# A change to a kernel

A Trainium2 kernel in raw Bass. Each change is traced through the code before it is run; then its result is given, and at the end why.

## The inputs

From the reference program:

~~~python
D_MODEL = 1024
BATCH = 1
SEQ = 512
DEPTH = 2
GRID_W = 64
CTX_LEN = 256
EPS = 1e-6
ROPE_BASE = 10000.0
HEAD_DIM = 64
SWA_HEADS = 6
SWA_KV_HEADS = 2
SWA_WINDOW = 128
SWA_BLOCK = 128
GDN_HEADS = 6
GDN_DK = 64
GDN_DV = 64
GDN_CONV = 5
GDN_CHUNK = 64
MLA_HEADS = 4
MLA_Q_RANK = 192
MLA_KV_RANK = 128
MLA_NOPE = 64
MLA_ROPE = 32
MLA_V = 64
MLA_BLOCK = 128
D_MIX = SWA_HEADS * HEAD_DIM + GDN_HEADS * GDN_DV + MLA_HEADS * MLA_V
GDN_QKV = 2 * GDN_HEADS * GDN_DK + GDN_HEADS * GDN_DV
PROJ_SPLITS = (SWA_HEADS * HEAD_DIM, SWA_KV_HEADS * HEAD_DIM, SWA_KV_HEADS * HEAD_DIM,
               GDN_QKV, GDN_HEADS * GDN_DV, 4 * GDN_HEADS,
               MLA_Q_RANK, MLA_KV_RANK, MLA_ROPE)
D_PROJ = sum(PROJ_SPLITS)
N_EXPERTS = 64
MOE_TOP_K = 8
MOE_GROUPS = 8
MOE_TOPK_GROUPS = 4
D_EXPERT = 256
D_SHARED = 256
ROUTED_SCALE = 2.5
MOE_BLOCK = 128
kernel_name = "hybrid_dit_hymba_swa_gdn_mla_moe"
~~~

The reference program's inputs, by name, type and shape:

~~~text
x: float32 [1, 512, 1024]
c: float32 [1, 1024]
ctx: float32 [1, 256, 1024]
c_ctx: float32 [1024]
ada_w: float32 [2, 1024, 6144]
ada_b: float32 [2, 6144]
mix_norm_pre: float32 [2, 1024]
mix_norm_post: float32 [2, 1024]
ffn_norm_pre: float32 [2, 1024]
ffn_norm_post: float32 [2, 1024]
w_in: float32 [2, 1024, 2552]
w_out: float32 [2, 1024, 1024]
swa_sink: float32 [2, 6]
gdn_conv_w: float32 [2, 5, 1152]
gdn_a_log: float32 [2, 2, 6]
gdn_dt_bias: float32 [2, 2, 6]
gdn_norm_w: float32 [2, 64]
mla_q_norm: float32 [2, 192]
mla_w_uq: float32 [2, 192, 384]
mla_kv_norm: float32 [2, 128]
mla_w_ukv: float32 [2, 128, 512]
router_w: float32 [2, 1024, 64]
router_bias: float32 [2, 64]
expert_w_gate: float32 [2, 64, 1024, 256]
expert_w_up: float32 [2, 64, 1024, 256]
expert_w_down: float32 [2, 64, 256, 1024]
shared_w_gate: float32 [2, 1024, 256]
shared_w_up: float32 [2, 1024, 256]
shared_w_down: float32 [2, 256, 1024]
~~~

## The kernel

This version passes the check below. Parts that the changes do not touch are left out, as marked.

~~~python
import numpy as np
import concourse.bass as bass
from concourse import mybir
from contextlib import ExitStack
F32 = mybir.dt.float32
I32 = mybir.dt.int32
ACT = mybir.ActivationFunctionType
ALU = mybir.AluOpType
AX = mybir.AxisListType
P = 128
D = 1024
DK = D // P
NLAYER = 2
SEQ, CTXN = 512, 256
NLT, NT = SEQ // P, (SEQ + CTXN) // P
NTOK = NT * P
EPS = 1e-6
GRID_W = 64
SWA_H, SWA_KV, HD = 6, 2, 64
GH = 6
MH, MNOPE, MROPE = 4, 64, 32
# ... lines 22 to 27 left out
W_VB = SWA_KV * HD + 4 * GH
# ... lines 29 to 31 left out
GCH = 3 * GH * HD
# ... lines 33 to 45 left out
def shape_constants():
    parts, at = {}, {}
# ... lines 48 to 68 left out
    def rope(dim):
        half = dim // 2
# ... lines 71 to 89 left out
        at[k] = (n, n + v.shape[1])
# ... lines 91 to 96 left out
def small_layout():
    at, n = {}, 0
    for k, w in COLS + ROWS:
        at[k] = (n, n + w)
        n += w
    return at, n
class Chain:
    def __init__(self, eng, sem):
        self.eng, self.sem, self.n = eng, sem, 0
    def __call__(self, ins):
        ins.then_inc(self.sem, 1)
        self.n += 1
        self.eng.wait_ge(self.sem, self.n)
# ... lines 110 to 119 left out
class Arena:
    def __init__(self, tensor, words):
        self.tensor, self.words, self.used = tensor, words, []
    def take(self, stack, name, shape, dt=F32, place=None):
        n = int(np.prod(shape[1:]))
        n += n % 2
        if place is None:
            at = 0
            for a, b in sorted(self.used):
                if a - at >= n:
                    break
                at = max(at, b)
        else:
            at = place
# ... lines 134 to 145 left out
ARENA_WORDS = 53200
# ... lines 147 to 151 left out
def build(nc, A, out):
# ... lines 153 to 163 left out
    with outer:
        arena = Arena(outer.enter_context(nc.sbuf_tensor("arena", [P, ARENA_WORDS], F32)), ARENA_WORDS)
        sbuf = arena.take
        psum = outer.enter_context(nc.psum_tensor("psum", [P, 8, 512], F32))
# ... lines 168 to 173 left out
        def cst(name, a=0, b=None):
            lo, hi = C_AT[name]
            return const[:, lo + a:(lo + b if b is not None else hi)]
        def par(l, name, a=0, b=None):
            lo, hi = S_AT[name]
            return small[:, l, lo + a:(lo + b if b is not None else hi)]
# ... lines 180 to 259 left out
        def make_rows(l, tag, kinds, rows):
            st, S = ExitStack(), Sems(nc, f"rows{tag}{l}")
            n_items = 2 * len(kinds)
            with st:
                col = sbuf(st, "col", [P, len(kinds), 2, DK])
                diag = sbuf(st, "diag", [P, 2, D])
                step, diag_ready, bcast, copied = S("step"), S("diag_ready"), S("bcast"), S("copied")
                with nc.Block() as block:
                    @block.vector
                    def _(dve):
                        ch = Chain(dve, step)
                        for j, (slot, gain, plus) in enumerate(kinds):
                            src = mod[:, l, slot * DK:(slot + 1) * DK, :].rearrange("p k s -> p s k")
# ... lines 273 to 304 left out
        def carve(block):
            at = [0]
# ... lines 307 to 319 left out
        def phase_front(l, nq, vb, featroom, lateroom, X):
# ... lines 321 to 323 left out
            feat, gqT, gkT = early(NT, GCH), early(3, NTOK), early(3, NTOK)
            sqT, skT, mqT, mkT, mv = late(3, NTOK), late(NTOK), late(MH, NTOK), late(MH, NTOK), late(NT, MH, HD)
# ... lines 326 to 336 left out
            with st:
# ... lines 338 to 361 left out
                sq_done, ms_done, rstd, step, h_ready, turned, cols_ready, lo_ready, hi_ready = (
# ... lines 363 to 366 left out
                prod, out_done, set_up, astep = S("prod"), S("out_done"), S("set_up"), S("astep")
# ... lines 368 to 377 left out
                with nc.Block() as block:
# ... lines 379 to 428 left out
                    def _(act):
# ... lines 430 to 434 left out
                        def evict_chan(j, s):
# ... lines 436 to 439 left out
                            nc.scalar.copy(chan[:, j, a:a + w], bank(n, w)).then_inc(out_done, 1)
# ... lines 441 to 445 left out
                        def take_feat(j):
                            act.wait_ge(ch_turned, j + 1)
                            b = 2 * (j % 2)
                            flat = psum[:, b:b + 2, :].rearrange("p b n -> p (b n)")[:, 0:NTOK]
                            nc.scalar.copy(feat[:, :, j * P:(j + 1) * P], flat.rearrange("p (i n) -> p i n", n=P)).then_inc(feat_ready, 1)
                        def evict_tok(i, c):
# ... lines 452 to 454 left out
                            if c == 0:
# ... lines 456 to 460 left out
                                nc.scalar.copy(p_[:, O_CKV:W_PATT], ps[:, W_VB + SWA_KV * HD:]).then_inc(out_done, 1)
# ... lines 462 to 466 left out
                            else:
                                nc.scalar.activation(z_[:, Z_A:], ps[:, 0:GH * HD - Z_A], ACT.Silu).then_inc(z_ready, 1)
                                nc.scalar.copy(p_[:, O_CQ:O_CKV], ps[:, GH * HD - Z_A:]).then_inc(out_done, 1)
                        def square_unit(i):
                            if i >= 2:
                                act.wait_ge(fss_done, i - 1)
                            nc.scalar.activation(sqf[:, i % 2], feat[:, i, 0:NQK], ACT.Square).then_inc(fsq_done, 1)
                        def take_unit(i):
                            act.wait_ge(u_turned, i + 1)
                            b = 2 * (i % 2)
                            flat = psum[:, b:b + 2, :].rearrange("p b n -> p (b n)")
                            nc.scalar.copy(gqT[:, :, i * P:(i + 1) * P], flat[:, 0:384].rearrange("p (m n) -> p m n", n=P))
                            nc.scalar.copy(gkT[:, :, i * P:(i + 1) * P], flat[:, 384:768].rearrange("p (m n) -> p m n", n=P)).then_inc(u_out, 1)
# ... lines 480 to 487 left out
                        def take_latent(i):
# ... lines 489 to 496 left out
                            nc.scalar.copy(skT[:, sl], psum[:, 0, 3 * P:4 * P]).then_inc(copied1, 1)
                        def take_heads(i):
# ... lines 499 to 502 left out
                            nc.scalar.copy(mkT[0:MQ, :, sl], psum[0:MQ, 1, :].rearrange("p (m n) -> p m n", n=P)).then_inc(copied2, 1)
# ... lines 504 to 548 left out
                    def _(dve):
# ... lines 550 to 597 left out
                        for i in range(NT):
# ... lines 599 to 601 left out
                            nc.vector.tensor_tensor(v, v, nrm[:, i].unsqueeze(2).to_broadcast([P, 12, HD]), ALU.mult).then_inc(unit_done, 1)
# ... lines 603 to 615 left out
                        for i in range(NT):
# ... lines 617 to 638 left out
                            nc.vector.scalar_tensor_tensor(out=cn[:, QR:QR + KVR], in0=p_[:, O_CKV:O_KR], scalar=ss[:, i, 1:2],
                                                           in1=par(l, "kv_norm"), op0=ALU.mult, op1=ALU.mult).then_inc(cn_done, 1)
# ... lines 641 to 656 left out
                            nc.vector.tensor_copy(km[:, :, MNOPE:MQ], kr[:, :].unsqueeze(1).to_broadcast([P, MH, MROPE])).then_inc(qk_done, 1)
                            dve.wait_ge(qk_done, i + 1)
                    @block.tensor
                    def _(pe):
# ... lines 661 to 768 left out
                        turn_latent(NT - 1)
                        up(NT - 1)
# ... lines 771 to 777 stand in the diff
                    swa = h < SWA_H
                    if i >= NLT:
# ... lines 780 to 785 left out
            NU = len(units)
            blocks = [(0, b) for b in range(4, 12)] + [(1, b) for b in range(4)] if l == 0 else [(1, b) for b in range(4, 12)]
            EVERY = NU // len(blocks)
            OUT, MOD = 6, 7
            st, S = ExitStack(), Sems(nc, f"at{l}")
            with st:
# ... lines 792 to 794 left out
                nb = sbuf(st, "nb", [P, 2])
                es = sbuf(st, "es", [P, 4, 2])
                den = sbuf(st, "den", [P, 4])
# ... lines 798 to 803 stand in the diff
                cat_out = S("cat_out")
                step, scored, nb_done, exp_done, turned, et_done, pv_done, out_done = (
                    S("step"), S("scored"), S("nb_done"), S("exp_done"), S("turned"), S("et_done"), S("pv_done"), S("out_done"))
# ... lines 807 to 809 left out
                with nc.Block() as block:
                    @block.sync
                    def _(sp):
# ... lines 813 to 816 left out
                        for h in range(SWA_H + MH):
                            sp.wait_ge(out_done, (h + 1) * nq)
                            a = h * HD if h < SWA_H else (SWA_H + GH + h - SWA_H) * HD
                            sp.dma_start(cat_dram[0:nq * P, a:a + HD].rearrange("(i p) n -> p i n", p=P), cat[:, :, a:a + HD]).then_inc(cat_out, 16)
                        sp.wait_ge(cat_out, 16 * (SWA_H + MH))
                    @block.tensor
                    def _(pe):
                        def score(u):
# ... lines 825 to 827 left out
                            if swa:
                                g, j = h // 3, h % 3
                                q, k = sqT[:, j, i * P:(i + 1) * P], kz[:, g]
                            else:
                                q, k = mqT[0:MQ, h - SWA_H, i * P:(i + 1) * P], mkT[0:MQ, h - SWA_H, :]
# ... lines 833 to 842 left out
                        def values(u):
# ... lines 844 to 847 left out
                            for c, kt in enumerate(keys):
                                v = vb[:, kt, (h // 3) * HD:(h // 3 + 1) * HD] if swa else mv[:, kt, h - SWA_H, :]
                                last = nc.tensor.matmul(psum[:, OUT, (u % 2) * HD:(u % 2 + 1) * HD], ET[:, u % 2, c * P:(c + 1) * P], v,
                                                        start=(c == 0), stop=(c == len(keys) - 1))
# ... lines 852 to 857 stand in the diff
                                pe.wait_ge(mod_zeroed, 1)
                            mod_product(wa[:, n % 2], MOD).then_inc(mod_prod, 1)
# ... lines 860 to 865 stand in the diff
                            n, at = u // EVERY, u % EVERY
                            if u + 1 < NU:
                                score(u + 1)
                            if n < len(blocks) and at == 1:
                                product(n)
                            if n < len(blocks) and at == 3:
                                turn_row(n)
# ... lines 873 to 878 stand in the diff
                        ch = Chain(dve, step)
                        def bias(u):
# ... lines 881 to 892 left out
                            m, o = mx[:, u % 2:u % 2 + 1], nb[:, u % 2:u % 2 + 1]
                            if swa:
                                ch(nc.vector.tensor_scalar(m, m, HD ** -0.5, par(l, "sink", h, h + 1), ALU.mult, ALU.max))
# ... lines 896 to 904 left out
                        def write(u):
                            h, i = units[u][0:2]
                            c = h * HD if h < SWA_H else (SWA_H + GH + h - SWA_H) * HD
                            dve.wait_ge(pv_done, u + 1)
# ... lines 909 to 927 stand in the diff
                        write(NU - 1)
                    @block.scalar
                    def _(act):
                        def exps(u):
# ... lines 932 to 936 left out
                            bias = nb[:, u % 2:u % 2 + 1]
                            if swa:
                                nc.scalar.activation(es[:, u % 4, 1:2], par(l, "sink", h, h + 1), ACT.Exp, bias=bias)
# ... lines 940 to 947 stand in the diff
                            n = len(units[u][4]) * P
                            act.wait_ge(turned, u + 1)
                            if u >= 2:
                                act.wait_ge(pv_done, u - 1)
                            nc.scalar.copy(ET[:, u % 2, 0:n], tflat[:, 0:n]).then_inc(et_done, 1)
                            m = u // EVERY
                            if m < len(blocks) and u % EVERY == 1:
                                act.wait_ge(mod_prod, m + 1)
# ... lines 956 to 984 stand in the diff
                masked, dt1_done, u_prod, wt_prod, u_copied, wt_copied = (
                    S("masked"), S("dt1_done"), S("u_prod"), S("wt_prod"), S("u_copied"), S("wt_copied"))
                x_prod, x_done, dt_prod, dt_done, tr_done, d_done = [
                    [S(f"{name}{c}") for c in range(4)] for name in ("x_prod", "x_done", "dt_prod", "dt_done", "tr_done", "d_done")]
                half = lambda r: slice(64 * r, 64 * r + 64)
                chain = lambda G, d: 2 * (G % 2) + d
                nth = lambda G, v: LAST * (G // 2) + v
                blk = lambda q, m: slice((3 * q + m) * CHUNK, (3 * q + m + 1) * CHUNK)
# ... lines 993 to 999 stand in the diff
                    for a in range(3):
                        live = [(G, a + 1)] if G < NT else []
                        if G and a < 2:
                            live.append((G - 1, a + 4))
                        slots.append((G, a, live))
# ... lines 1005 to 1023 stand in the diff
                                nc.scalar.activation(KO[:, H, d], psum[:, d, 0:GW], ACT.Exp).then_inc(exp_done, 1)
                        def take_q(H):
                            for d in range(2):
                                act.wait_ge(q_turned, 2 * H + d + 1)
                                nc.scalar.copy(QT[:, H, d], psum[:, d, 0:GW]).then_inc(q_copied, 1)
                        def take_inverse(G, v):
                            for d in range(2):
                                c = chain(G, d)
                                act.wait_ge(tr_done[c], nth(G, v) + 1)
                                nc.scalar.copy(U[:, G, d], psum[:, 4 + c, 0:GW]).then_inc(d_done[c], 1)
                        def tail(G):
                            for d in range(2):
                                act.wait_ge(u_prod, 2 * G + d + 1)
                                nc.scalar.copy(U[:, G, d], psum[:, 4 + chain(G, d), 0:GW]).then_inc(u_copied, 1)
                            act.wait_ge(wt_prod, 2 * G + 2)
                            for d in range(2):
                                nc.scalar.copy(WT[:, G, d].rearrange("p (m r c) -> p r m c", r=2, c=CHUNK),
# ... lines 1041 to 1056 left out
                    def _(pool):
# ... lines 1058 to 1063 left out
                        wide = lambda ap: ap.unsqueeze(1).unsqueeze(1).to_broadcast([P, 2, 3, CHUNK])
                        def exponents(H):
                            for d in range(2):
                                nc.gpsimd.tensor_tensor(qmn(KO[:, H, d]), wide(cst("reach", d * CHUNK, (d + 1) * CHUNK)),
                                                        per_head(g, H, d), ALU.mult).then_inc(trig_done, 1)
                                nc.gpsimd.tensor_tensor(qmn(U[:, H, d]), wide(cst("beyond", d * CHUNK, (d + 1) * CHUNK)),
                                                        per_head(nb, H, d), ALU.add).then_inc(trig_done, 1)
                        def queries(H):
                            for d in range(2):
                                scaled(QT[:, H, d], feat[:, H, 0:GH * HD], eg, H, d).then_inc(qe_done, 1)
                        def first_level(H):
                            for d in range(2):
# ... lines 1076 to 1080 left out
                                nc.gpsimd.tensor_tensor(v6(DT[:, H % 3, d]), v6(WT[:, H, d]), b6(cst("level", lo, lo + CHUNK)), ALU.mult).then_inc(masked, 1)
                                pool.wait_ge(masked, n + 1)
                                nc.gpsimd.tensor_tensor(v6(DT[:, H % 3, d]), b6(cst("unit")), v6(DT[:, H % 3, d]), ALU.subtract).then_inc(dt1_done, 1)
                        def keys(H):
                            for d in range(2):
                                n = 2 * H + d
                                if H >= 2:
                                    pool.wait_ge(wt_prod, n - 3)
# ... lines 1089 to 1098 stand in the diff
                            if H + 1 < NT:
                                exponents(H + 1)
                                queries(H + 1)
# ... lines 1102 to 1118 stand in the diff
                                if H:
                                    pe.wait_ge(q_copied, 2 * (H - 1) + d + 1)
                                nc.tensor.matmul(psum[:, d, 0:GW], cst("chunk"), KO[:, H, d], start=True, stop=False)
                                nc.tensor.matmul(psum[:, d, 0:GW], cst("ident"), U[:, H, d], start=False, stop=True).then_inc(rowed, 1)
                        def products(H):
# ... lines 1124 to 1127 left out
                            for f, other in ((0, gkT), (1, gqT)):
                                for m in range(3):
                                    for q in range(2):
                                        for r in range(2):
                                            sl = slice(H * P + 64 * r, H * P + 64 * r + 64)
                                            last = nc.tensor.matmul(psum[half(r), 2 + q, (3 * f + m) * CHUNK:(3 * f + m + 1) * CHUNK],
                                                                    gkT[half(q), m, sl], other[half(q), m, sl], start=True, stop=True)
                            last.then_inc(kk_done, 1)
                        def turn_q(H):
                            for d in range(2):
# ... lines 1138 to 1140 left out
                                for k in range(3):
                                    last = nc.tensor.transpose(psum[:, d, k * P:(k + 1) * P], QT[:, H, d, k * P:(k + 1) * P], cst("ident"))
# ... lines 1143 to 1175 left out
                        def solve(G):
                            pe.wait_ge(it_done, 2 * min(G + 3, NT))
                            for d in range(2):
# ... lines 1179 to 1187 left out
                                for m, q in heads:
                                    h = 2 * m + q
                                    for r in range(2):
                                        last = nc.tensor.matmul(psum[half(q), 2 + r, 192 * d + m * HD:192 * d + (m + 1) * HD],
                                                                kg[half(r), G % 2, d, h * HD:(h + 1) * HD], DT[half(r), G % 3, d, blk(q, m)], start=True, stop=True)
# ... lines 1193 to 1197 left out
                        for G, a, live in slots:
# ... lines 1199 to 1212 left out
                                if v < LAST:
                                    turn_inverse(T, v)
                            if a == 2 and G + 1 < NT:
# ... lines 1216 to 1237 stand in the diff
                                dve.wait_ge(exp_done, 2 * H + d + 1)
                                nc.vector.tensor_tensor(two(WT[:, H, d]), psum[:, 2:4, 0:192], two(KO[:, H, d]), ALU.mult).then_inc(lt_done, 1)
                                nc.vector.tensor_tensor(two(IT[:, H, d]), psum[:, 2:4, 192:384], two(KO[:, H, d]), ALU.mult).then_inc(it_done, 1)
# ... lines 1241 to 1246 left out
                        def update(G, v):
                            for d in range(2):
                                c = chain(G, d)
                                dve.wait_ge(dt_prod[c], nth(G, v - 1) + 1)
                                nc.vector.tensor_tensor(DT[:, G % 3, d], DT[:, G % 3, d], psum[:, 4 + c, 0:GW], ALU.subtract).then_inc(dt_done[c], 1)
# ... lines 1252 to 1266 left out
        def phase_gdn_scan(l, nq, U, WT, QT, IT, KO, gS, ob, wo, ct, sz, w_in, c_in):
# ... lines 1268 to 1271 left out
            half = lambda r: slice(64 * r, 64 * r + 64)
# ... lines 1273 to 1277 left out
            with st:
# ... lines 1279 to 1287 left out
                with nc.Block() as block:
# ... lines 1289 to 1295 left out
                    def _(pool):
                        nc.gpsimd.memset(state[:, :, :], 0.0).then_inc(zeroed, 1)
                        nc.gpsimd.memset(decayed[:, :, :], 0.0).then_inc(zeroed, 1)
                        for t in range(NSTEP):
                            if t:
                                for d in range(2):
                                    pool.wait_ge(s_done, 2 * (t - 1) + d + 1)
                                    i, r = orders[d][t] // 2, orders[d][t] % 2
                                    nc.gpsimd.tensor_tensor(decayed[:, d].rearrange("p (m e) -> p m e", e=HD),
                                                            state[:, d].rearrange("p (m e) -> p m e", e=HD),
                                                            gS[:, i, r, d].unsqueeze(2).to_broadcast([P, 3, HD]), ALU.mult).then_inc(dec_done, 1)
                            if t and wanted[t - 1] and second_visit(t - 1):
                                pool.wait_ge(dec_done, 2 * t)
                                pool.wait_ge(o_copied, 2 * n_out[t])
                                for d in range(2):
                                    i, r = orders[d][t - 1] // 2, orders[d][t - 1] % 2
                                    nc.gpsimd.tensor_tensor(ob[half(r), i], ob[half(r), i], late[half(r), t % 2], ALU.add).then_inc(added, 1)
# ... lines 1313 to 1315 left out
                        for d in range(2):
                            i, r = orders[d][NSTEP - 1] // 2, orders[d][NSTEP - 1] % 2
                            nc.gpsimd.tensor_tensor(ob[half(r), i], ob[half(r), i], late[half(r), NSTEP % 2], ALU.add).then_inc(added, 1)
                    @block.tensor
                    def _(pe):
                        pe.wait_ge(zeroed, 2)
                        for t in range(NSTEP):
                            at = [(d, orders[d][t] // 2, orders[d][t] % 2) for d in range(2)]
# ... lines 1324 to 1359 left out
                    def _(dve):
                        dve.wait_ge(zeroed, 2)
                        for t in range(NSTEP):
                            at = [(d, orders[d][t] // 2, orders[d][t] % 2) for d in range(2)]
                            for d, i, r in at:
# ... lines 1365 to 1367 left out
                                nc.vector.tensor_tensor(hq(vn[half(r), :]), hq(U[half(r), i, d]), me(psum[half(r), 0:2, 0:3 * HD]), ALU.subtract).then_inc(vn_done, 1)
# ... lines 1369 to 1374 left out
                    def _(act):
                        for t in range(NSTEP):
# ... lines 1377 to 1381 left out
                            for d in range(2):
                                i, r = orders[d][t] // 2, orders[d][t] % 2
                                dst = late[half(r), (t + 1) % 2] if second_visit(t) else ob[half(r), i]
                                nc.scalar.copy(hq(dst), psum[half(r), 2 + 2 * d:4 + 2 * d, :].rearrange("p q (m n) -> p q m n", n=P)[:, :, 0:3, 0:HD]).then_inc(o_copied, 1)
# ... lines 1386 to 1393 left out
        def phase_tail(l, nq, ob, W, dest, wk, idx, plan, route_keep, xg, gathered, xT, xT_ready, sz, w_in, c_in, T):
# ... lines 1395 to 1405 left out
            with st:
# ... lines 1407 to 1454 left out
                turned_c, hT_ready, lg_prod, score_done, step, mh_set = (
# ... lines 1456 to 1464 left out
                with nc.Block() as block:
# ... lines 1466 to 1524 left out
                    def _(act):
# ... lines 1526 to 1530 left out
                        def take_cat(i):
# ... lines 1532 to 1534 left out
                            nc.scalar.copy(two(cT[:, i % 2]), psum[:, 0:2, :]).then_inc(cT_ready, 1)
# ... lines 1536 to 1544 left out
                        def take_h(i):
                            act.wait_ge(turned_c, i + 1)
                            act.dma_start(h2_dram[i * P:(i + 1) * P, :], hh[:, i % 2]).then_inc(h_out[i % 2], 16)
                            nc.scalar.copy(two(hT[:, i]), psum[:, 6:8, :]).then_inc(hT_ready, 1)
# ... lines 1549 to 1551 left out
                        def gate_shared(t):
# ... lines 1553 to 1556 left out
                            nc.scalar.copy(su_[:, t % 2], psum[:, 2 + t % 2, DE:2 * DE]).then_inc(up_done, 1)
                        def take_hidden(t):
# ... lines 1559 to 1561 left out
                            nc.scalar.copy(hTe[:, t % 2], psum[:, 7, 0:DE]).then_inc(hTe_ready, 1)
                        def take_shared(t):
# ... lines 1564 to 1569 left out
                            nc.scalar.copy(two(yb[:, r]), psum[:, 4:6, :]).then_inc(yb_ready, 1)
# ... lines 1571 to 1575 left out
                        def take_row(n):
                            j, s = spreads[n]
                            act.wait_ge(spread_done, n + 1)
                            nc.scalar.copy(two(rows[:, j, s]), psum[:, 4 + 2 * (n % 2):6 + 2 * (n % 2), :]).then_inc(row_copied, 1)
# ... lines 1580 to 1682 left out
                                last = nc.tensor.matmul(psum[:, 0, i * NE:(i + 1) * NE], cst("before") if j == i else cst("ones"), M[:, j],
                                                        start=(j == 0), stop=(j == i))
# ... lines 1685 to 1758 left out
                    def _(dve):
# ... lines 1760 to 1763 left out
                        def gate(i):
# ... lines 1765 to 1791 left out
                        def choose(i):
# ... lines 1793 to 1805 left out
                            flat = lambda ap: ap.rearrange("p a b -> p (a b)")
# ... lines 1807 to 1827 left out
                        for j, (slot, gain, plus) in enumerate(kinds):
                            src = mod[:, l, slot * DK:(slot + 1) * DK, :].rearrange("p k s -> p s k")
# ... lines 1830 to 1881 left out
                        for i in range(nq):
# ... lines 1883 to 1886 left out
                            V.tensor_tensor(bo[i % 2], cst("iota")[:, 0:NB].unsqueeze(1).to_broadcast([P, TOPK, NB]),
                                            b8[:, i].unsqueeze(2).to_broadcast([P, TOPK, NB]), ALU.is_equal).then_inc(same_ready, 1)
# ... lines 1889 to 1906 left out
        def phase_experts(l, nq, W, idx, plan, xs, ys, wk, route_keep, xg, gathered, xT, xT_ready):
# ... lines 1908 to 1910 left out
            with st:
# ... lines 1912 to 1917 left out
                step = S("step")
# ... lines 1919 to 1926 left out
                with nc.Block() as block:
# ... lines 1928 to 2014 left out
                    def _(act):
                        def take_x(r):
                            nc.scalar.copy(xT[:, r].rearrange("p (b n) -> p b n", b=2), psum[:, 0:2, :]).then_inc(xT_ready, 1)
# ... lines 2018 to 2022 left out
                        with act.Fori(0, NB // 2) as i:
                            with act.If(pairs > i):
# ... lines 2025 to 2030 left out
                                for r in range(2):
# ... lines 2032 to 2034 left out
                                    nc.scalar.copy(yb[:, r, 0:512], psum[:, LEFT[r], :]).then_inc(ys_ready, 1)
# ... lines 2036 to 2038 left out
                        for r in range(2):
                            act.wait_ge(y_out[r], 16 * pairs + 16)
                            nc.scalar.copy(sg[:, r, 0:2], yb[:, r, 0:2]).then_inc(stores_done, 1)
# ... lines 2042 to 2071 left out
        def phase_combine(l, nq, dest, wk, xs, ys):
# ... lines 2073 to 2077 left out
            with st:
# ... lines 2079 to 2089 left out
                step, used, summed, left_squared, right_squared, ms_done, rs_done, x_ready, mh_set = (
# ... lines 2091 to 2093 left out
                with nc.Block() as block:
# ... lines 2095 to 2123 left out
                    def _(act):
# ... lines 2125 to 2132 left out
                        for s in range(NS):
                            act.wait_ge(spread, s + 1)
                            nc.scalar.copy(rows[:, s].rearrange("p (c n) -> p c n", c=2), psum[:, 4 + 2 * s:6 + 2 * s, :]).then_inc(rows_ready, 1)
# ... lines 2136 to 2163 left out
                    def _(dve):
# ... lines 2165 to 2167 left out
                        for s in range(NS):
                            nc.vector.tensor_tensor(diag[:, s].rearrange("p (k c) -> p k c", c=P),
                                                    cst("ident").unsqueeze(1).to_broadcast([P, DK, P]),
                                                    col[:, s].unsqueeze(2).to_broadcast([P, DK, P]), ALU.mult).then_inc(diag_ready, 1)
# ... lines 2172 to 2205 left out
        def mixer(l, nq, outer_st):
            keep, feats, att = ExitStack(), ExitStack(), ExitStack()
            with keep:
                gS = sbuf(keep, "gS", [P, NT, 2, 2, 3])
                w0 = max(b for a, b in arena.used) + NT * GH * HD
                with feats:
                    featroom = sbuf(feats, "featroom", [P, NT * GCH + 6 * NTOK])
# ... lines 2213 to 2215 left out
                        phase_modulation(front_rows(featroom)[0], x_in)
                    vb = sbuf(feats, "vb", [P, NT, W_VB])
                    with att:
# ... lines 2219 to 2229 stand in the diff
                W = arena.tensor[0:P, w0:w0 + WRING * WSLOT]
                T = Sems(nc, f"ta{l}")
                w_in, c_in = T("w_in"), [T("c_in0"), T("c_in1")]
                wo, rows, cT, ct = merge_room(W)
                phase_gdn_scan(l, nq, U, WT, QT, IT, KO, gS, ob, wo, ct, sz, w_in, c_in)
            sbuf(outer_st, "W_high", [P, WSLOT], place=last)
# ... lines 2236 to 2266 left out
def kernel(**inputs):
# ... lines 2268 to 2271 left out
    I = {k: _np.asarray(v) for k, v in inputs.items()}
# ... lines 2273 to 2289 left out
    gate = _np.concatenate([I["shared_w_gate"][:, None], I["expert_w_gate"]], 1)
# ... lines 2291 to 2314 left out
~~~

## The check

Each version is built for the chip and then run in the instruction-level simulator with its race detector on. The run must end, and the outputs must be finite and agree with the reference within bounds. A version can fail by a data race, a semaphore race, a deadlock, NaN or inf, wrong values, a read of memory that it has not written, or a refusal by the build. The simulator fills memory that was never written with NaN and refuses most reads of bytes that still belong to an earlier tile.

## Change 1, to the kernel above

~~~diff
--- before.py
+++ after.py
@@ -771,7 +771,12 @@
                         turn_heads(NT - 1)
                 S.end()
             return feat, gqT, gkT, sqT, skT, mqT, mkT, mv
-        def phase_attention(l, nq, vb, sqT, skT, mqT, mkT, mv, cat):
+        def phase_attention(l, nq, vb, sqT, skT, mqT, mkT, mv, cat, gates_of, gS):
+            g, nbg, eg, ek = gates_of
+            H2 = 2 * GH
+            B0 = SWA_KV * HD
+            ALL, HALF = NT * H2, 2 * NT * H2
+            GATE_U = 9
             units = []
             for h in range(SWA_H + MH):
                 for i in range(nq):
@@ -798,6 +803,14 @@
                 kz = sbuf(st, "kz", [P, SWA_KV, NTOK])
                 wa = sbuf(st, "wa", [P, 2, DK, 512])
                 row = sbuf(st, "row", [P, 512])
+                sp_ = sbuf(st, "softplus", [P, NT, 2 * H2])
+                tmp = sbuf(st, "softtmp", [P, NT, 2 * H2])
+                na = sbuf(st, "na", [P, H2])
+                gc = sbuf(st, "gc", [P, NT, H2])
+                sm = sbuf(st, "sm", [P, 4 * NT * H2])
+                sums_taken = S("sums_taken")
+                gstep, gastep, g_ready, sums, gc_ready, eg_ready = (
+                    S("gstep"), S("gastep"), S("g_ready"), S("sums"), S("gc_ready"), S("eg_ready"))
                 kz_ready = S("kz_ready")
                 wa_in, mod_zeroed, mod_prod, row_ready, mod_turned, mod_stored = (
                     [S("wa_in0"), S("wa_in1")], S("mod_zeroed"), S("mod_prod"), S("row_ready"), S("mod_turned"), S("mod_stored"))
@@ -852,6 +865,8 @@
                             last.then_inc(pv_done, 1)
                         def product(n):
                             pe.wait_ge(wa_in[n % 2], 16 * (n // 2) + 16)
+                            if n == GATE_U // EVERY + 1:
+                                pe.wait_ge(sums_taken, 1)
                             if n:
                                 pe.wait_ge(mod_stored, n)
                             else:
@@ -860,6 +875,18 @@
                         def turn_row(n):
                             pe.wait_ge(row_ready, n + 1)
                             mod_turn(row, MOD).then_inc(mod_turned, 1)
+                        def gate_sums():
+                            pe.wait_ge(g_ready, 1)
+                            pe.wait_ge(mod_stored, GATE_U // EVERY + 1)
+                            gv = g.rearrange("p i h -> p (i h)")
+                            for d in range(2):
+                                nc.tensor.matmul(psum[:, MOD, d * NT * GH:(d + 1) * NT * GH], cst("tri", d * P, (d + 1) * P),
+                                                 g[:, :, d * GH:(d + 1) * GH], start=True, stop=True)
+                            nc.tensor.matmul(psum[:, MOD, ALL:HALF], cst("chunk"), gv, start=True, stop=True)
+                            for r in range(2):
+                                last = nc.tensor.matmul(psum[:, MOD, HALF + r * NT * H2:HALF + (r + 1) * NT * H2],
+                                                        cst("half", r * P, (r + 1) * P), gv, start=True, stop=True)
+                            last.then_inc(sums, 1)
                         pe.wait_ge(kz_ready, 2 * SWA_KV)
                         score(0)
                         for u in range(NU):
@@ -873,6 +900,8 @@
                             if u:
                                 values(u - 1)
                             turn(u)
+                            if u == GATE_U:
+                                gate_sums()
                         values(NU - 1)
                     @block.vector
                     def _(dve):
@@ -909,19 +938,50 @@
                             nc.vector.tensor_scalar(cat[:, i, c:c + HD], psum[:, OUT, (u % 2) * HD:(u % 2 + 1) * HD], den[:, u % 4:u % 4 + 1], None,
                                                     ALU.mult).then_inc(out_done, 1)
                             dve.wait_ge(out_done, u + 1)
-                        for g in range(SWA_KV):
-                            nc.vector.memset(kz[64 - 64 * g:128 - 64 * g, g], 0.0).then_inc(kz_ready, 1)
+                        gch = Chain(dve, gstep)
+                        def soft_args():
+                            gch(nc.vector.tensor_scalar(sp_[:, :, 0:H2], vb[:, :, B0:B0 + H2], -1.0, None, ALU.mult))
+                            gch(nc.vector.tensor_tensor(sp_[:, :, H2:2 * H2], vb[:, :, B0 + H2:B0 + 2 * H2],
+                                                        par(l, "dt_bias").unsqueeze(1).to_broadcast([P, NT, H2]), ALU.add))
+                        def log_gates():
+                            dve.wait_ge(gastep, 4)
+                            gch(nc.vector.scalar_tensor_tensor(out=sp_[:, :, :], in0=sp_[:, :, :], scalar=0.0, in1=tmp[:, :, :], op0=ALU.max, op1=ALU.add))
+                            nc.vector.scalar_tensor_tensor(out=g, in0=sp_[:, :, H2:2 * H2], scalar=-1.0,
+                                                           in1=na[:, :].unsqueeze(1).to_broadcast([P, NT, H2]),
+                                                           op0=ALU.mult, op1=ALU.mult).then_inc(g_ready, 1)
+                        def take_sums():
+                            dve.wait_ge(sums, 1)
+                            nc.vector.tensor_copy(sm[:, :], psum[:, MOD, 0:4 * NT * H2]).then_inc(sums_taken, 1)
+                            dve.wait_ge(sums_taken, 1)
+                        def exponents_of():
+                            for d in range(2):
+                                gch(nc.vector.tensor_copy(gc[:, :, d * GH:(d + 1) * GH],
+                                                          sm[:, d * NT * GH:(d + 1) * NT * GH].rearrange("p (i h) -> p i h", h=GH)))
+                            gch(nc.vector.scalar_tensor_tensor(out=nbg, in0=sp_[:, :, 0:H2], scalar=-1.0, in1=gc[:, :, :],
+                                                               op0=ALU.mult, op1=ALU.subtract))
+                            nc.vector.tensor_tensor(ek, sm[:, ALL:HALF].rearrange("p (i h) -> p i h", h=H2), nbg,
+                                                    ALU.add).then_inc(gc_ready, 1)
+                        for g_ in range(SWA_KV):
+                            nc.vector.memset(kz[64 - 64 * g_:128 - 64 * g_, g_], 0.0).then_inc(kz_ready, 1)
                         nc.vector.memset(psum[:, MOD, :], 0.0).then_inc(mod_zeroed, 1)
                         for u in range(NU):
                             n, at = u // EVERY, u % EVERY
                             if n < len(blocks) and at == 4:
                                 dve.wait_ge(mod_turned, n + 1)
                                 mod_store(*blocks[n], MOD).then_inc(mod_stored, 1)
+                            if u == GATE_U + 1:
+                                take_sums()
                             bias(u)
                             if u >= 2:
                                 write(u - 2)
                             if u >= 1:
                                 norm(u - 1)
+                            if u == 1:
+                                soft_args()
+                            if u == 7:
+                                log_gates()
+                            if u == GATE_U + 1:
+                                exponents_of()
                         if NU >= 2:
                             write(NU - 2)
                         norm(NU - 1)
@@ -940,8 +1000,24 @@
                             nc.scalar.activation(E[:, u % 2, 0:b - a], sflat(u)[:, a:b], ACT.Exp, bias=bias,
                                                  scale=HD ** -0.5 if swa else MQ ** -0.5,
                                                  accum_out=es[:, u % 4, 0:1]).then_inc(exp_done, 1)
-                        for g in range(SWA_KV):
-                            nc.scalar.copy(kz[64 * g:64 * g + 64, g], skT[64 * g:64 * g + 64, :]).then_inc(kz_ready, 1)
+                        gch = Chain(act, gastep)
+                        def soft_logs():
+                            gch(nc.scalar.activation(na[:, :], par(l, "a_log"), ACT.Exp))
+                            act.wait_ge(gstep, 2)
+                            gch(nc.scalar.activation(tmp[:, :, :], sp_[:, :, :], ACT.Abs))
+                            gch(nc.scalar.activation(tmp[:, :, :], tmp[:, :, :], ACT.Exp, scale=-1.0))
+                            gch(nc.scalar.activation(tmp[:, :, :], tmp[:, :, :], ACT.Ln, bias=1.0))
+                        def gate_exps():
+                            act.wait_ge(gc_ready, 1)
+                            nc.scalar.activation(eg, gc[:, :, :], ACT.Exp).then_inc(eg_ready, 1)
+                            nc.scalar.activation(ek, ek, ACT.Exp).then_inc(eg_ready, 1)
+                            for r in range(2):
+                                for q in range(2):
+                                    src = sm[64 * q:64 * q + 64, HALF + r * NT * H2:HALF + (r + 1) * NT * H2].rearrange(
+                                        "p (i d m q) -> p i d m q", d=2, m=3, q=2)
+                                    nc.scalar.activation(gS[64 * q:64 * q + 64, :, r], src[:, :, :, :, q], ACT.Exp).then_inc(eg_ready, 1)
+                        for g_ in range(SWA_KV):
+                            nc.scalar.copy(kz[64 * g_:64 * g_ + 64, g_], skT[64 * g_:64 * g_ + 64, :]).then_inc(kz_ready, 1)
                         for u in range(min(2, NU)):
                             exps(u)
                         for u in range(NU):
@@ -956,29 +1032,23 @@
                                 if m:
                                     act.wait_ge(mod_turned, m)
                                 nc.scalar.copy(row[:, :], psum[:, MOD, :]).then_inc(row_ready, 1)
+                            if u == 4:
+                                soft_logs()
+                            if u == 11:
+                                gate_exps()
                             if u + 2 < NU:
                                 exps(u + 2)
+                        act.wait_ge(eg_ready, 6)
                 S.end()
-        def phase_gdn_prepare(l, vb, feat, gqT, gkT, U, WT, QT, IT, KO, gS):
+        def phase_gdn_prepare(l, feat, gqT, gkT, U, WT, QT, IT, KO, gates_of):
             st, S = ExitStack(), Sems(nc, f"gp{l}")
-            H2 = 2 * GH
-            B0 = SWA_KV * HD
+            g, nb, eg, ek = gates_of[0:4]
             GW = GH * CHUNK
             LAST = NLEV - 1
             with st:
                 X = sbuf(st, "Xl", [P, 4, GW])
                 DT = sbuf(st, "DT", [P, 3, 2, GW])
                 kg = sbuf(st, "kg", [P, 2, 2, GW])
-                sp_ = sbuf(st, "softplus", [P, NT, 2 * H2])
-                tmp = sbuf(st, "softtmp", [P, NT, 2 * H2])
-                g = sbuf(st, "g", [P, NT, H2])
-                na = sbuf(st, "na", [P, H2])
-                gc = sbuf(st, "gc", [P, NT, H2])
-                nb = sbuf(st, "nbg", [P, NT, H2])
-                eg = sbuf(st, "eg", [P, NT, H2])
-                ek = sbuf(st, "ek", [P, NT, H2])
-                step, astep, g_ready, sums, gc_ready, eg_ready = (
-                    S("step"), S("astep"), S("g_ready"), S("sums"), S("gc_ready"), S("eg_ready"))
                 trig_done, rowed, exp_done, kk_done, lt_done, it_done, qe_done, q_turned, q_copied, ko_done, kg_done = (
                     S("trig_done"), S("rowed"), S("exp_done"), S("kk_done"), S("lt_done"), S("it_done"), S("qe_done"),
                     S("q_turned"), S("q_copied"), S("ko_done"), S("kg_done"))
@@ -993,7 +1063,6 @@
                 v6 = lambda ap: ap.rearrange("p (b n) -> p b n", n=CHUNK)
                 b6 = lambda ap: ap.unsqueeze(1).to_broadcast([P, GH, CHUNK])
                 two = lambda ap: ap.rearrange("p (q x) -> p q x", q=2)
-                flat = lambda ap: ap.rearrange("p i h -> p (i h)")
                 heads = [(m, q) for m in range(3) for q in range(2)]
                 slots = []
                 for G in range(NT + 1):
@@ -1005,19 +1074,6 @@
                 with nc.Block() as block:
                     @block.scalar
                     def _(act):
-                        ch = Chain(act, astep)
-                        ch(nc.scalar.activation(na[:, :], par(l, "a_log"), ACT.Exp))
-                        act.wait_ge(step, 2)
-                        ch(nc.scalar.activation(tmp[:, :, :], sp_[:, :, :], ACT.Abs))
-                        ch(nc.scalar.activation(tmp[:, :, :], tmp[:, :, :], ACT.Exp, scale=-1.0))
-                        ch(nc.scalar.activation(tmp[:, :, :], tmp[:, :, :], ACT.Ln, bias=1.0))
-                        act.wait_ge(gc_ready, 1)
-                        nc.scalar.activation(eg[:, :, :], gc[:, :, :], ACT.Exp).then_inc(eg_ready, 1)
-                        nc.scalar.activation(ek[:, :, :], ek[:, :, :], ACT.Exp).then_inc(eg_ready, 1)
-                        for r in range(2):
-                            for q in range(2):
-                                src = psum[64 * q:64 * q + 64, 2 + r, 0:NT * H2].rearrange("p (i d m q) -> p i d m q", d=2, m=3, q=2)
-                                nc.scalar.activation(gS[64 * q:64 * q + 64, :, r], src[:, :, :, :, q], ACT.Exp).then_inc(eg_ready, 1)
                         def gates(H):
                             for d in range(2):
                                 act.wait_ge(rowed, 2 * H + d + 1)
@@ -1089,10 +1145,7 @@
                                 scaled(kg[:, H % 2, d], feat[:, H, GH * HD:2 * GH * HD], eg, H, d).then_inc(kg_done, 1)
                                 pool.wait_ge(it_done, n + 1)
                                 scaled(KO[:, H, d], feat[:, H, GH * HD:2 * GH * HD], ek, H, d).then_inc(ko_done, 1)
-                        pool.wait_ge(g_ready, 1)
-                        pool.wait_ge(gc_ready, 1)
                         exponents(0)
-                        pool.wait_ge(eg_ready, 2)
                         queries(0)
                         for H in range(NT):
                             first_level(H)
@@ -1102,17 +1155,6 @@
                             keys(H)
                     @block.tensor
                     def _(pe):
-                        pe.wait_ge(g_ready, 1)
-                        gv = flat(g[:, :, :])
-                        for d in range(2):
-                            nc.tensor.matmul(psum[:, d, 0:NT * GH], cst("tri", d * P, (d + 1) * P),
-                                             g[:, :, d * GH:(d + 1) * GH], start=True, stop=True)
-                        nc.tensor.matmul(psum[:, 4, 0:NT * H2], cst("chunk"), gv, start=True, stop=True)
-                        for r in range(2):
-                            last = nc.tensor.matmul(psum[:, 2 + r, 0:NT * H2], cst("half", r * P, (r + 1) * P), gv, start=True, stop=True)
-                        last.then_inc(sums, 1)
-                        pe.wait_ge(gc_ready, 1)
-                        pe.wait_ge(eg_ready, 6)
                         def gate_rows(H):
                             for d in range(2):
                                 pe.wait_ge(trig_done, 2 * (2 * H + d + 1))
@@ -1216,22 +1258,6 @@
                                 turn_inverse(G + 1, 0)
                     @block.vector
                     def _(dve):
-                        ch = Chain(dve, step)
-                        ch(nc.vector.tensor_scalar(sp_[:, :, 0:H2], vb[:, :, B0:B0 + H2], -1.0, None, ALU.mult))
-                        ch(nc.vector.tensor_tensor(sp_[:, :, H2:2 * H2], vb[:, :, B0 + H2:B0 + 2 * H2],
-                                                   par(l, "dt_bias").unsqueeze(1).to_broadcast([P, NT, H2]), ALU.add))
-                        dve.wait_ge(astep, 4)
-                        ch(nc.vector.scalar_tensor_tensor(out=sp_[:, :, :], in0=sp_[:, :, :], scalar=0.0, in1=tmp[:, :, :], op0=ALU.max, op1=ALU.add))
-                        nc.vector.scalar_tensor_tensor(out=g[:, :, :], in0=sp_[:, :, H2:2 * H2], scalar=-1.0,
-                                                       in1=na[:, :].unsqueeze(1).to_broadcast([P, NT, H2]),
-                                                       op0=ALU.mult, op1=ALU.mult).then_inc(g_ready, 1)
-                        dve.wait_ge(sums, 1)
-                        for d in range(2):
-                            ch(nc.vector.tensor_copy(gc[:, :, d * GH:(d + 1) * GH], psum[:, d, 0:NT * GH].rearrange("p (i h) -> p i h", h=GH)))
-                        ch(nc.vector.scalar_tensor_tensor(out=nb[:, :, :], in0=sp_[:, :, 0:H2], scalar=-1.0, in1=gc[:, :, :],
-                                                          op0=ALU.mult, op1=ALU.subtract))
-                        nc.vector.tensor_tensor(ek[:, :, :], psum[:, 4, 0:NT * H2].rearrange("p (i h) -> p i h", h=H2), nb[:, :, :],
-                                                ALU.add).then_inc(gc_ready, 1)
                         def gated(H):
                             dve.wait_ge(kk_done, H + 1)
                             for d in range(2):
@@ -2219,11 +2245,13 @@
                         lateroom = sbuf(att, "lateroom", [P, (4 + 2 * MH) * NTOK + NT * MH * HD])
                         feat, gqT, gkT, sqT, skT, mqT, mkT, mv = phase_front(l, nq, vb, featroom, lateroom, X)
                         cat = sbuf(att, "cat", [P, nq, D])
-                        phase_attention(l, nq, vb, sqT, skT, mqT, mkT, mv, cat)
+                        at = ARENA_WORDS - 4 * NT * 2 * GH
+                        gates_of = [sbuf(feats, f"gate{k}", [P, NT, 2 * GH], place=at + k * NT * 2 * GH) for k in range(4)]
+                        phase_attention(l, nq, vb, sqT, skT, mqT, mkT, mv, cat, gates_of, gS)
                     last = w0 + (WRING - 1) * WSLOT
                     room = carve(sbuf(keep, "scanroom", [P, 10 * NT * GH * HD], place=last))
                     U, WT, QT, IT, KO = [room(NT, 2, GH * HD) for _ in range(5)]
-                    phase_gdn_prepare(l, vb, feat, gqT, gkT, U, WT, QT, IT, KO, gS)
+                    phase_gdn_prepare(l, feat, gqT, gkT, U, WT, QT, IT, KO, gates_of)
                 ob = sbuf(outer_st, "ob", [P, NT, GH * HD])
                 sbuf(outer_st, "W_low", [P, (WRING - 1) * WSLOT], place=w0)
                 sz = sbuf(outer_st, "sz", [P, 2, GH * HD])
~~~

### Trace

1. Hunks in order.
   - Attention signature: takes `gates_of, gS`; sets `H2`=12, `B0`=128, `ALL`=72, `HALF`=144, `GATE_U`=9.
   - Attention storage: `sp_`, `tmp`, `na`, `gc`, `sm`, and seven semaphores.
   - PE: `product` gains a `sums_taken` wait; `gate_sums` writes PSUM bank 7 (`MOD`) at u=9.
   - DVE: `soft_args` (u=1), `log_gates` (u=7), `take_sums` and `exponents_of` (u=10).
   - ACT: `soft_logs` (u=4), `gate_exps` (u=11), a final wait `eg_ready` 6.
   - Prepare: gate tiles, semaphores, `flat`, both chains and the opening gate work go, with the Pool and PE waits on them.
   - Mixer: four gate tiles at the arena top, in `feats`.

2. Schedule numbers. Layer 0 has 12 blocks. If `nq` is 6, NU is 60 and EVERY is 5. Layer 1 has 8 blocks; with `nq` 4, NU is 40 and EVERY is 5. `GATE_U // EVERY` is 1, so the extra PE wait falls in `product(2)`, at u=11, and `gate_sums` waits for `mod_stored` 2. Every trigger (1, 4, 7, 9, 10, 11) is below NU in both layers.

3. Can bank 7 be touched by two engines at once? Block 1: PE `product(1)` at u=6, ACT copies `row` at its u=6, PE `turn_row(1)` at u=8 after `row_ready` 2, DVE `mod_store` at u=9 after `mod_turned` 2, giving `mod_stored` 2. `gate_sums` waits for that 2, so ACT's and DVE's reads are finished. DVE reads the sums after `sums` 1. PE next writes bank 7 at u=11 behind `sums_taken` 1, and ACT's next read is behind `mod_prod` 3. The next `mod_store` is at u=14. Every handover carries a completion increment.

4. Does sharing the bank spoil accumulation? Columns are 0:36, 36:72, 72:144, 144:216, 216:288, disjoint and within 512. Each matmul is a whole group with `start=True, stop=True`. The Trainium skill's PSUM page says `first_mm` clears bits over the bank, not data, so earlier column results survive and no partial group is open. `sm` holds 4·6·12 = 288 words, matching.

5. `row` copies all of bank 7 and the only zeroing is the one `memset`. Could the sums left there hurt block 2? They are written and finite. `mod_turn` and `mod_product` bodies are left out, but the bank already carries the turned data of blocks 0 and 1 when the next `product` writes, so it was not kept zero between blocks. Nothing printed requires zeros there; no NaN can arise from it.

6. Deadlock around u=9 and u=10. DVE at u=10 waits for `sums` before `bias(10)`. PE reaches `gate_sums` after `score(10)`, `values(8)`, `turn(9)`. `values(8)` needs `et_done` 9, which ACT gives at its u=8 before `exps(10)`. `turn(9)` needs `exps(9)`, which ACT runs at its u=7 after `bias(9)`, which DVE ran at u=9. The `exps(10)` that does need `bias(10)` comes after all of these on ACT. `g_ready` comes from DVE u=7. No cycle shows, though the waits inside `score` and `turn` are left out.

7. Deadlock in the earlier chain. DVE u=1: `soft_args` makes `gstep` 1, 2. ACT u=4: `na`, wait `gstep` 2, Abs, Exp, Ln, `gastep` 1..4. That precedes `exps(6)`; DVE at u=4 or 5 can only wait for earlier exps. DVE u=7 waits `gastep` 4, at the end of its trip, after `bias(7)`. ACT at u=4 needs `turned` 5, unconnected with DVE u=7. At u=11 ACT waits `gc_ready`, produced at DVE u=10 after `norm(9)`, which needs only `exps(9)`. Closed: each cross-engine wait on `gstep`, `gastep` and `gc_ready` points to an earlier trip.

8. Data through that chain. `sp_` is overwritten in place by DVE only after ACT's `gastep` 4, so ACT's Abs read is over. `gch` waits for 3 before `g` reads `sp_`; `na` is covered by `gastep`. `g` reaches PE by `g_ready`. `sm` is waited by `dve.wait_ge(sums_taken, 1)` before `gc` is copied, which matters because the Trainium skill warns that a VectorE op does not make the next op's read safe. `gc` is chained at 4 and 5, `nbg` at 6, then `ek` increments `gc_ready`. ACT reads `gc`, `ek` and `sm` after that. The in-place Exp of `ek` has no other reader until the next phase.

9. Values. `tri` sums feed `gc`; `nbg` is the same expression; `ek` was chunk sum plus `nb` and is now `sm[:, 72:144]` plus `nbg`. The `gS` source for r=0 is `sm[.., 144:216]`, r=1 is 216:288, with the same `i d m q` split. All equal to the removed formulas. `vb` gate columns 128:152 are filled in the front phase, whose block is over.

10. Semaphores: each new one has one incrementing engine, and each wait names a cumulative count (`gstep` up to 6, `gastep` 4, `eg_ready` 6). No mixed counting is visible.

11. Names. `for g in` became `for g_ in`, so the closures see the gate tile; `score` assigns its own local `g`. `nb` in attention remains the bias tile, the gate one is `nbg`. In prepare, `nb`, `eg`, `ek` come from `gates_of[0:4]`. Whether a left-out line still uses `flat`, `H2`, `ch` or `step` cannot be seen; the printed uses all went with the removed code.

12. Removed waits in prepare. Pool's `exponents(0)` reads `g` and `nb`, `queries(0)` reads `eg`: produced in the previous block. There ACT ends with `act.wait_ge(eg_ready, 6)`, following `gc_ready`, so all four tiles and `gS` have landed before ACT leaves. PE's removed waits for `gc_ready` and `eg_ready` guarded banks 0 to 4 against readers of the sums, and no such reader remains; its `g_ready` wait was for the sum matmuls, which went too.

13. Operands. PE reads SBUF and writes fp32 PSUM; DVE copies PSUM to SBUF; Pool touches SBUF only. ACT reads and writes at partitions 0 and 64. DVE pairs start at partition 0.

14. Space. Gates occupy words 52912 to 53200, taken while `cat` and `lateroom` are live. The `scanroom` of 23040 words starts at `last`, built from `w0`, WRING and WSLOT, the last two left out, so the overlap cannot be formed. Prepare itself drops its small tiles; attention grows by 660 words. The tiles live in `feats`, so they outlast attention and are released after prepare.

15. Weighing. No fault was reached. The riskiest new access is the use of bank 7 by `gate_sums`, closed by `pe.wait_ge(mod_stored, GATE_U // EVERY + 1)` and `pe.wait_ge(sums_taken, 1)`. What is left is a placement clash at the arena top or a stale name in left-out lines, both build-time. The forecast is that the version passes.

Verdict before the run: it passes the check (chance of passing: 80 in 100).

### Result

The version passed the check. It also gave the right result on a Trainium2 chip.

## Why change 1 passed

A near version failed with a data race:

~~~text
PsumBankConflict: PSUM bank conflict (core 0): DVE READ(psum) and the earlier PE WRITE(psum) both use PSUM bank 6, partitions 0-31, and nothing orders them: the earlier instruction is PE instruction #696 and engine DVE is only synchronized with PE instructions through #686.
Prior Instruction I-1986 :  PE Matmult out=[dt.float32@psum_set+3416:[[4096, 128], [1, 72]]] in=[dt.float32@arena_set+52912:[[53200, 128], [1, 72]], dt.float32@arena_set+768:[[53200, 128], [1, 128]]] start_tensor_calc=True stop_tensor_calc=True tile_size=(128, 128) tile_position=(0, 0)  update:S[at0_sums]++1
[cut]
~~~

From that version to this one (the hunks that bear on the fault; 2 others are left out):

~~~diff
--- before.py
+++ after.py
@@ -776,6 +776,6 @@
             H2 = 2 * GH
             B0 = SWA_KV * HD
-            GATE = 2 * HD
-            SUM, ALL, HALF = GATE, GATE + NT * H2, GATE + 2 * NT * H2
+            ALL, HALF = NT * H2, 2 * NT * H2
+            GATE_U = 9
             units = []
             for h in range(SWA_H + MH):
@@ -864,4 +866,6 @@
                         def product(n):
                             pe.wait_ge(wa_in[n % 2], 16 * (n // 2) + 16)
+                            if n == GATE_U // EVERY + 1:
+                                pe.wait_ge(sums_taken, 1)
                             if n:
                                 pe.wait_ge(mod_stored, n)
@@ -874,11 +878,12 @@
                         def gate_sums():
                             pe.wait_ge(g_ready, 1)
+                            pe.wait_ge(mod_stored, GATE_U // EVERY + 1)
                             gv = g.rearrange("p i h -> p (i h)")
                             for d in range(2):
-                                nc.tensor.matmul(psum[:, OUT, SUM + d * NT * GH:SUM + (d + 1) * NT * GH], cst("tri", d * P, (d + 1) * P),
+                                nc.tensor.matmul(psum[:, MOD, d * NT * GH:(d + 1) * NT * GH], cst("tri", d * P, (d + 1) * P),
                                                  g[:, :, d * GH:(d + 1) * GH], start=True, stop=True)
-                            nc.tensor.matmul(psum[:, OUT, ALL:HALF], cst("chunk"), gv, start=True, stop=True)
+                            nc.tensor.matmul(psum[:, MOD, ALL:HALF], cst("chunk"), gv, start=True, stop=True)
                             for r in range(2):
-                                last = nc.tensor.matmul(psum[:, OUT, HALF + r * NT * H2:HALF + (r + 1) * NT * H2],
+                                last = nc.tensor.matmul(psum[:, MOD, HALF + r * NT * H2:HALF + (r + 1) * NT * H2],
                                                         cst("half", r * P, (r + 1) * P), gv, start=True, stop=True)
                             last.then_inc(sums, 1)
@@ -896,5 +901,5 @@
                                 values(u - 1)
                             turn(u)
-                            if u == 8:
+                            if u == GATE_U:
                                 gate_sums()
                         values(NU - 1)
@@ -945,12 +950,15 @@
                                                            in1=na[:, :].unsqueeze(1).to_broadcast([P, NT, H2]),
                                                            op0=ALU.mult, op1=ALU.mult).then_inc(g_ready, 1)
+                        def take_sums():
+                            dve.wait_ge(sums, 1)
+                            nc.vector.tensor_copy(sm[:, :], psum[:, MOD, 0:4 * NT * H2]).then_inc(sums_taken, 1)
+                            dve.wait_ge(sums_taken, 1)
                         def exponents_of():
-                            dve.wait_ge(sums, 1)
                             for d in range(2):
                                 gch(nc.vector.tensor_copy(gc[:, :, d * GH:(d + 1) * GH],
-                                                          psum[:, OUT, SUM + d * NT * GH:SUM + (d + 1) * NT * GH].rearrange("p (i h) -> p i h", h=GH)))
+                                                          sm[:, d * NT * GH:(d + 1) * NT * GH].rearrange("p (i h) -> p i h", h=GH)))
                             gch(nc.vector.scalar_tensor_tensor(out=nbg, in0=sp_[:, :, 0:H2], scalar=-1.0, in1=gc[:, :, :],
                                                                op0=ALU.mult, op1=ALU.subtract))
-                            nc.vector.tensor_tensor(ek, psum[:, OUT, ALL:HALF].rearrange("p (i h) -> p i h", h=H2), nbg,
+                            nc.vector.tensor_tensor(ek, sm[:, ALL:HALF].rearrange("p (i h) -> p i h", h=H2), nbg,
                                                     ALU.add).then_inc(gc_ready, 1)
                         for g_ in range(SWA_KV):
@@ -962,4 +970,6 @@
                                 dve.wait_ge(mod_turned, n + 1)
                                 mod_store(*blocks[n], MOD).then_inc(mod_stored, 1)
+                            if u == GATE_U + 1:
+                                take_sums()
                             bias(u)
                             if u >= 2:
@@ -1004,5 +1014,5 @@
                             for r in range(2):
                                 for q in range(2):
-                                    src = psum[64 * q:64 * q + 64, OUT, HALF + r * NT * H2:HALF + (r + 1) * NT * H2].rearrange(
+                                    src = sm[64 * q:64 * q + 64, HALF + r * NT * H2:HALF + (r + 1) * NT * H2].rearrange(
                                         "p (i d m q) -> p i d m q", d=2, m=3, q=2)
                                     nc.scalar.activation(gS[64 * q:64 * q + 64, :, r], src[:, :, :, :, q], ACT.Exp).then_inc(eg_ready, 1)
~~~

The passing change works mainly because of where and when `gate_sums` uses PSUM. It writes bank 7 (`MOD`) at u=9, after `pe.wait_ge(mod_stored, GATE_U // EVERY + 1)`, that is `mod_stored` 2. That count arrives only after block 1's `row` copy, `mod_turn` and `mod_store` have finished with the bank. DVE copies all 288 columns to `sm` behind `sums`. The next `product` in the bank, n=2 at u=11, waits for `sums_taken` 1. All later reads of the sums by the gate work, ACT's for `gS` included, are from SBUF.

The near version wrote the sums to `OUT`, bank 6, at u=8. Its matmul at offset 3416 lies at column 344 of bank 6: `HALF` 272 plus 72, the r=1 matmul. No wait in its printed `gate_sums` ordered that write against DVE's reads of `OUT`. The message puts DVE at PE #686 while #696 writes. The reader is likely `write(7)`, whose `pv_done` wait covers PE only through the last matmul of `values(7)`, which comes before `gate_sums`; the message does not name it.

Disjoint columns did not help. The deciding rule is the Trainium skill's PSUM page, and the message agrees: two engines must be ordered by bank and quadrant, not by address.

The trace in hindsight. The forecast was right. Step 3 decided it: it walked block 1 through bank 7 and closed each handover with `mod_stored` 2, `sums` 1 and `sums_taken` 1. The recount agrees: EVERY is 5 in both layers with `nq` 6 and 4, the sums take 288 words, the gates start at 52912, attention grows by 660 words, and `gstep` reaches 6.

Steps 2, 5, 6, 7, 11 and 14 rested partly on left-out lines: the value of `nq`, the bodies of `mod_product`, `mod_turn`, `score`, `turn` and `norm`, possible stale names, and WRING and WSLOT. The simulator pass settles those doubts for the build, for deadlock and for values. The chip result, given separately, shows a right result there too.

To carry over. When work is added to a PSUM bank that another pipeline uses, find a point in that pipeline where every engine's access to the bank has finished, wait for that count before the write, and hold the pipeline's next write until the result is copied out. Disjoint columns of the same bank and quadrants give no protection.
